# Output projection phase: moving the RMS-norm sum of squares from a VectorE reduction into accumulating TensorE matmuls

A Trainium2 kernel in raw Bass, reviewed for correctness before it was run.

## The reference

~~~python
import math
import jax, jax.numpy as jnp
from jax import lax
import numpy as np
D_MODEL = 1024
BATCH = 1
SEQ = 2048
DEPTH = 1
DEC_BATCH = 8
DEC_SEQ = 1
PAST_LEN = 1024
PAGE_SIZE = 128
DN_HEADS = 4
DN_DK = 128
DN_DV = 128
CONV_W = 4
CHUNK = 64
AT_HEADS = 8
AT_HD = 64
DIL_PAIRS = ((128, 1), (512, 4), (2048, 16))
WIN_MAX = max(w for w, _ in DIL_PAIRS)
BAND_BLK = 128
NUM_BUCKETS = 32
MAX_DIST = 2048
FFN_HIDDEN = -(-8 * D_MODEL // (3 * 256)) * 256
PLE_DIM = 256
RMS_EPS = 1e-6
DN_QK = DN_HEADS * DN_DK
DN_V = DN_HEADS * DN_DV
CONV_CH = 2 * DN_QK + DN_V
AT_W = AT_HEADS * AT_HD
MIX_W = DN_V + AT_W
IN_SPLITS = (CONV_CH, CONV_CH + DN_V, CONV_CH + DN_V + DN_HEADS, CONV_CH + DN_V + 2 * DN_HEADS,
             CONV_CH + DN_V + 2 * DN_HEADS + AT_W, CONV_CH + DN_V + 2 * DN_HEADS + 2 * AT_W)
IN_COLS = CONV_CH + DN_V + 2 * DN_HEADS + 3 * AT_W
kernel_name = 'hybrid_gated_delta_dilated_swa_step'
def rmsnorm(x, g):
    xf = x.astype(jnp.float32)
    y = xf * lax.rsqrt(jnp.mean(xf * xf, axis=-1, keepdims=True) + RMS_EPS)
    return (y * g.astype(jnp.float32)).astype(x.dtype)
def l2norm(x):
    xf = x.astype(jnp.float32)
    return xf * lax.rsqrt(jnp.sum(xf * xf, axis=-1, keepdims=True) + 1e-6)
def t5_bucket(n):
    max_exact = NUM_BUCKETS // 2
    n = np.asarray(n)
    large = max_exact + (np.log(np.maximum(n, 1) / max_exact) / math.log(MAX_DIST / max_exact)
                         * (NUM_BUCKETS - max_exact)).astype(np.int32)
    large = np.minimum(large, NUM_BUCKETS - 1)
    return np.where(n < max_exact, n, large).astype(np.int32)
def pair_bias(rel_bias, d, nw):
    return rel_bias[t5_bucket(np.arange(nw) * d)].T.astype(jnp.float32)
def short_conv(u, ctx, w):
    t = u.shape[1]
    ucat = jnp.concatenate([ctx.astype(u.dtype), u], axis=1)
    out = ucat[:, 0:t] * w[0]
    for i in range(1, CONV_W):
        out = out + ucat[:, i:i + t] * w[i]
    return out, ucat[:, -(CONV_W - 1):]
def gated_delta_chunked(q, k, v, beta, g):
    q, k, v = (t.astype(jnp.float32) for t in (q, k, v))
    B, S, H, DK = q.shape
    DV = v.shape[-1]
    N = S // CHUNK
    def chunks(t):
        return jnp.moveaxis(t.reshape(B, N, CHUNK, H, -1), 3, 2)
    qc, kc, vc = chunks(q), chunks(k), chunks(v)
    bc = jnp.moveaxis(beta.reshape(B, N, CHUNK, H), 3, 2)
    gc = jnp.cumsum(jnp.moveaxis(g.reshape(B, N, CHUNK, H), 3, 2), axis=-1)
    incl = np.tril(np.ones((CHUNK, CHUNK), bool))
    strict = np.tril(np.ones((CHUNK, CHUNK), bool), -1)
    decay = jnp.exp(jnp.where(incl, gc[..., :, None] - gc[..., None, :], -jnp.inf))
    kb = kc * bc[..., None]
    lower = jnp.where(strict, jnp.einsum('bnhid,bnhjd->bnhij', kb, kc) * decay, 0.0)
    a_mat = lower + jnp.eye(CHUNK, dtype=jnp.float32)
    u = lax.linalg.triangular_solve(a_mat, vc * bc[..., None], left_side=True, lower=True)
    w = lax.linalg.triangular_solve(a_mat, kb * jnp.exp(gc)[..., None], left_side=True, lower=True)
    intra = jnp.where(incl, jnp.einsum('bnhid,bnhjd->bnhij', qc, kc) * decay, 0.0)
    q_dec = qc * jnp.exp(gc)[..., None]
    k_dec = kc * jnp.exp(gc[..., -1:] - gc)[..., None]
    g_last = jnp.exp(gc[..., -1])
    def step(state, xs):
        u_i, w_i, q_i, k_i, a_i, gl_i = xs
        v_new = u_i - jnp.einsum('bhcd,bhde->bhce', w_i, state)
        o_i = jnp.einsum('bhcd,bhde->bhce', q_i, state) + jnp.einsum('bhij,bhje->bhie', a_i, v_new)
        state = state * gl_i[..., None, None] + jnp.einsum('bhcd,bhce->bhde', k_i, v_new)
        return state, o_i
    xs = tuple(jnp.moveaxis(t, 1, 0) for t in (u, w, q_dec, k_dec, intra, g_last))
    s_fin, o = lax.scan(step, jnp.zeros((B, H, DK, DV), jnp.float32), xs)
    o = jnp.moveaxis(jnp.moveaxis(o, 0, 1), 2, 3).reshape(B, S, H, DV)
    return o, s_fin
def gated_delta_recurrent(q, k, v, beta, g, state):
    xs = tuple(jnp.moveaxis(t.astype(jnp.float32), 1, 0) for t in (q, k, v, beta, g))
    def step(s, x):
        q_t, k_t, v_t, b_t, g_t = x
        s = s * jnp.exp(g_t)[..., None, None]
        kv = jnp.einsum('bhd,bhde->bhe', k_t, s)
        delta = (v_t - kv) * b_t[..., None]
        s = s + k_t[..., :, None] * delta[..., None, :]
        return s, jnp.einsum('bhd,bhde->bhe', q_t, s)
    s_fin, o = lax.scan(step, state.astype(jnp.float32), xs)
    return jnp.moveaxis(o, 0, 1), s_fin
def merge_by_denominator(outs, lses):
    wts = jax.nn.softmax(jnp.stack(lses, 0), axis=0)
    return jnp.sum(wts[..., None] * jnp.stack(outs, 0), axis=0)
def band_attention_strided(q, k, v, bias, d, nw):
    B, S, H, E = q.shape
    M = S // d
    nb = -(-M // BAND_BLK)
    Mp = nb * BAND_BLK
    def to_blocks(t):
        t = t.reshape(B, M, d, H, E).transpose(0, 2, 1, 3, 4)
        t = jnp.pad(t, ((0, 0), (0, 0), (0, Mp - M), (0, 0), (0, 0)))
        return t.reshape(B, d, nb, BAND_BLK, H, E)
    def with_prev(t):
        prev = jnp.pad(t, ((0, 0), (0, 0), (1, 0), (0, 0), (0, 0), (0, 0)))[:, :, :-1]
        return jnp.concatenate([prev, t], axis=3)
    qb = to_blocks(q)
    kk = with_prev(to_blocks(k))
    vv = with_prev(to_blocks(v))
    rel = BAND_BLK + np.arange(BAND_BLK)[:, None] - np.arange(2 * BAND_BLK)[None, :]
    m_key = (np.arange(nb)[:, None, None] - 1) * BAND_BLK + np.arange(2 * BAND_BLK)[None, None, :]
    valid = (rel >= 0) & (rel < nw) & (m_key >= 0)
    b = bias[:, np.clip(rel, 0, nw - 1)]
    s = jnp.einsum('bdnqhe,bdnkhe->bdnhqk', qb, kk, preferred_element_type=jnp.float32) * (E ** -0.5) + b
    s = jnp.where(valid[:, None], s, -jnp.inf)
    m = jnp.max(s, axis=-1, keepdims=True)
    pr = jnp.exp(s - m)
    den = jnp.sum(pr, axis=-1)
    o = jnp.einsum('bdnhqk,bdnkhe->bdnqhe', pr, vv.astype(jnp.float32)) / jnp.moveaxis(den, -1, -2)[..., None]
    lse = m[..., 0] + jnp.log(den)
    o = o.reshape(B, d, Mp, H, E)[:, :, :M].transpose(0, 2, 1, 3, 4).reshape(B, S, H, E)
    lse = jnp.moveaxis(lse, -1, -2).reshape(B, d, Mp, H)[:, :, :M].transpose(0, 2, 1, 3).reshape(B, S, H)
    return o, lse
def dilated_attention_prompt(q, k, v, rel_bias):
    outs, lses = [], []
    for w, d in DIL_PAIRS:
        nw = w // d + 1
        o, l = band_attention_strided(q, k, v, pair_bias(rel_bias, d, nw), d, nw)
        outs.append(o)
        lses.append(l)
    n_keep = min(WIN_MAX, q.shape[1])
    return merge_by_denominator(outs, lses), k[:, -n_keep:], v[:, -n_keep:]
def dilated_attention_sample(q, k, v, win_k, win_v, rel_bias):
    W = win_k.shape[1]
    T = q.shape[1]
    E = q.shape[-1]
    kc = jnp.concatenate([win_k.astype(k.dtype), k], axis=1)
    vc = jnp.concatenate([win_v.astype(v.dtype), v], axis=1)
    outs, lses = [], []
    for w, d in DIL_PAIRS:
        nw = w // d + 1
        idx = W + np.arange(T)[:, None] - d * np.arange(nw)[None, :]
        valid = idx >= 0
        idx = np.maximum(idx, 0)
        kg = kc[:, idx]
        vg = vc[:, idx]
        s = jnp.einsum('bthe,btjhe->bthj', q, kg, preferred_element_type=jnp.float32) * (E ** -0.5) + pair_bias(rel_bias, d, nw)
        s = jnp.where(valid[:, None, :], s, -jnp.inf)
        m = jnp.max(s, axis=-1, keepdims=True)
        pr = jnp.exp(s - m)
        den = jnp.sum(pr, axis=-1)
        outs.append(jnp.einsum('bthj,btjhe->bthe', pr, vg.astype(jnp.float32)) / den[..., None])
        lses.append(m[..., 0] + jnp.log(den))
    return merge_by_denominator(outs, lses), kc[:, -W:], vc[:, -W:]
def decoder_layer(x, p, state, rel_bias, g_pre_mix, w_in, conv_w, a_log, dt_bias, g_dn_out, w_out, g_post_mix,
                  g_pre_ffn, w_gate_up, w_down, g_post_ffn, w_ple_proj, w_ple_gate, g_ple):
    B, S, _ = x.shape
    h = rmsnorm(x, g_pre_mix)
    proj = h @ w_in
    qkv_dn, z_dn, b_dn, a_dn, q_at, k_at, v_at = jnp.split(proj, IN_SPLITS, axis=-1)
    conv_ctx = jnp.zeros((B, CONV_W - 1, CONV_CH), x.dtype) if state is None else state[0]
    qkv_c, new_conv = short_conv(qkv_dn, conv_ctx, conv_w)
    qkv_c = jax.nn.silu(qkv_c)
    q, k, v = jnp.split(qkv_c, [DN_QK, 2 * DN_QK], axis=-1)
    q = l2norm(q.reshape(B, S, DN_HEADS, DN_DK)) * (DN_DK ** -0.5)
    k = l2norm(k.reshape(B, S, DN_HEADS, DN_DK))
    v = v.reshape(B, S, DN_HEADS, DN_DV)
    beta = jax.nn.sigmoid(b_dn.astype(jnp.float32))
    g = -jnp.exp(a_log.astype(jnp.float32)) * jax.nn.softplus(a_dn.astype(jnp.float32) + dt_bias.astype(jnp.float32))
    if state is None:
        o_dn, new_delta = gated_delta_chunked(q, k, v, beta, g)
    else:
        o_dn, new_delta = gated_delta_recurrent(q, k, v, beta, g, state[1])
    o_dn = rmsnorm(o_dn.astype(x.dtype), g_dn_out) * jax.nn.silu(z_dn.reshape(B, S, DN_HEADS, DN_DV))
    q_at = q_at.reshape(B, S, AT_HEADS, AT_HD)
    k_at = k_at.reshape(B, S, AT_HEADS, AT_HD)
    v_at = v_at.reshape(B, S, AT_HEADS, AT_HD)
    if state is None:
        o_at, new_wk, new_wv = dilated_attention_prompt(q_at, k_at, v_at, rel_bias)
    else:
        o_at, new_wk, new_wv = dilated_attention_sample(q_at, k_at, v_at, state[2], state[3], rel_bias)
    mix = jnp.concatenate([o_dn.reshape(B, S, DN_V), o_at.astype(x.dtype).reshape(B, S, AT_W)], axis=-1) @ w_out
    x = x + rmsnorm(mix, g_post_mix)
    gt, up = jnp.split(rmsnorm(x, g_pre_ffn) @ w_gate_up, 2, axis=-1)
    x = x + rmsnorm((jax.nn.silu(gt) * up) @ w_down, g_post_ffn)
    x = x + rmsnorm(jax.nn.sigmoid(x @ w_ple_gate) * (p.astype(x.dtype) @ w_ple_proj), g_ple)
    return x, new_conv, new_delta, new_wk, new_wv
def setup_inputs(seed: int = 0) -> dict:
    key = jax.random.key(seed)
    ks = jax.random.split(key, 24)
    f32 = jnp.float32
    def nrm(k, shape, s=1.0):
        return jax.random.normal(k, shape, f32) * s
    def gain(k, shape):
        return 1.0 + 0.02 * jax.random.normal(k, shape, f32)
    w_buf = min(WIN_MAX, PAST_LEN)
    dt = jnp.exp(jax.random.uniform(ks[13], (DEPTH, DN_HEADS), f32, math.log(1e-3), math.log(1e-1)))
    return {
        'x_prompt': nrm(ks[0], (BATCH, SEQ, D_MODEL)),
        'x_sample': nrm(ks[1], (DEC_BATCH, DEC_SEQ, D_MODEL)),
        'cache_conv': nrm(ks[2], (DEPTH, DEC_BATCH, CONV_W - 1, CONV_CH)),
        'state_delta': nrm(ks[3], (DEPTH, DEC_BATCH, DN_HEADS, DN_DK, DN_DV), DN_DK ** -0.5),
        'cache_win_k': nrm(ks[4], (DEPTH, DEC_BATCH, w_buf, AT_HEADS, AT_HD)),
        'cache_win_v': nrm(ks[5], (DEPTH, DEC_BATCH, w_buf, AT_HEADS, AT_HD)),
        'p_prompt': nrm(ks[6], (DEPTH, BATCH, SEQ, PLE_DIM)),
        'p_sample': nrm(ks[7], (DEPTH, DEC_BATCH, DEC_SEQ, PLE_DIM)),
        'rel_bias': nrm(ks[8], (NUM_BUCKETS, AT_HEADS), 0.5),
        'g_pre_mix': gain(ks[9], (DEPTH, D_MODEL)),
        'w_in': nrm(ks[10], (DEPTH, D_MODEL, IN_COLS), D_MODEL ** -0.5),
        'conv_w': nrm(ks[11], (DEPTH, CONV_W, CONV_CH), CONV_W ** -0.5),
        'a_log': jnp.log(jax.random.uniform(ks[12], (DEPTH, DN_HEADS), f32, 1.0, 16.0)),
        'dt_bias': dt + jnp.log(-jnp.expm1(-dt)),
        'g_dn_out': gain(ks[14], (DEPTH, DN_DV)),
        'w_out': nrm(ks[15], (DEPTH, MIX_W, D_MODEL), MIX_W ** -0.5),
        'g_post_mix': gain(ks[16], (DEPTH, D_MODEL)),
        'g_pre_ffn': gain(ks[17], (DEPTH, D_MODEL)),
        'w_gate_up': nrm(ks[18], (DEPTH, D_MODEL, 2 * FFN_HIDDEN), D_MODEL ** -0.5),
        'w_down': nrm(ks[19], (DEPTH, FFN_HIDDEN, D_MODEL), FFN_HIDDEN ** -0.5),
        'g_post_ffn': gain(ks[20], (DEPTH, D_MODEL)),
        'w_ple_proj': nrm(ks[21], (DEPTH, PLE_DIM, D_MODEL), PLE_DIM ** -0.5),
        'w_ple_gate': nrm(ks[22], (DEPTH, D_MODEL, D_MODEL), D_MODEL ** -0.5),
        'g_ple': gain(ks[23], (DEPTH, D_MODEL)),
    }
def reference(x_prompt, x_sample, cache_conv, state_delta, cache_win_k, cache_win_v, p_prompt, p_sample,
              rel_bias, g_pre_mix, w_in, conv_w, a_log, dt_bias, g_dn_out, w_out, g_post_mix,
              g_pre_ffn, w_gate_up, w_down, g_post_ffn, w_ple_proj, w_ple_gate, g_ple):
    yp, ys = x_prompt, x_sample
    conv_p, delta_p, wk_p, wv_p = [], [], [], []
    conv_s, delta_s, wk_s, wv_s = [], [], [], []
    for i in range(DEPTH):
        lw = (g_pre_mix[i], w_in[i], conv_w[i], a_log[i], dt_bias[i], g_dn_out[i], w_out[i], g_post_mix[i],
              g_pre_ffn[i], w_gate_up[i], w_down[i], g_post_ffn[i], w_ple_proj[i], w_ple_gate[i], g_ple[i])
        yp, c1, d1, k1, v1 = decoder_layer(yp, p_prompt[i], None, rel_bias, *lw)
        ys, c2, d2, k2, v2 = decoder_layer(
            ys, p_sample[i], (cache_conv[i], state_delta[i], cache_win_k[i], cache_win_v[i]), rel_bias, *lw)
        conv_p.append(c1); delta_p.append(d1); wk_p.append(k1); wv_p.append(v1)
        conv_s.append(c2); delta_s.append(d2); wk_s.append(k2); wv_s.append(v2)
    return (yp, ys, jnp.stack(conv_p), jnp.stack(delta_p), jnp.stack(wk_p), jnp.stack(wv_p),
            jnp.stack(conv_s), jnp.stack(delta_s), jnp.stack(wk_s), jnp.stack(wv_s))
_drawn_inputs = setup_inputs
def setup_inputs(seed=0):
    import zlib
    import numpy as np
    out = dict(_drawn_inputs(seed))
    spreads = {}
    factors = {'g_dn_out': 4.009,
     'g_post_mix': 3.834,
     'g_pre_ffn': 3.762,
     'g_post_ffn': 20.204,
     'g_ple': 25.544}
    for name, (base, spread) in spreads.items():
        noise = np.random.default_rng([zlib.crc32(name.encode()), seed]).standard_normal(out[name].shape)
        drawn = base * np.exp(spread * noise) if base else spread * noise
        out[name] = __import__('jax').numpy.asarray(drawn.astype(out[name].dtype))
    for name, factor in factors.items():
        out[name] = (out[name] * factor).astype(out[name].dtype)
    return out
~~~

## The kernel before

This version passed the check below.

Parts that the change does not touch are left out, as marked.

~~~python
from contextlib import ExitStack
import numpy as np
import concourse.bass as bass
from concourse import mybir
F32 = mybir.dt.float32
F32R = mybir.dt.float32r
ALU = mybir.AluOpType
ACT = mybir.ActivationFunctionType
AX_X = mybir.AxisListType.X
P = 128
D = 1024
S = 2048
NSAMP = 8
TB = 412
NB = 5
TOK = NB * TB
KD = D // P
HEADS, DK = 4, 128
AH, HD = 8, 64
FF = 2816
KF = FF // P
PLE = 256
KP = PLE // P
EPS = 1e-6
BIG = 1e30
DILS = (1, 4, 16)
UROW = AH * HD + 2 * AH
PAST = 1024
def allocators(nc, ctx):
    semaphores = []
    def sbuf(name, shape, dtype):
        return ctx.enter_context(nc.sbuf_tensor(name, shape, dtype))
    def psum(name, shape, dtype):
        return ctx.enter_context(nc.psum_tensor(name, shape, dtype))
    def sem(name):
        semaphores.append(nc.alloc_semaphore(name))
# ... lines 37 to 48 left out
N_DN, N_Z, N_AT = 12, 4, 12
NT = N_DN + N_Z + N_AT
ROW = 2088
SAMP0 = 3 + S
def norm_and_input_projection(nc, t):
    with ExitStack() as ctx:
# ... lines 55 to 107 left out
        BLK = KD * TB
# ... lines 109 to 115 left out
        CONV_COLS = SAMP0 + 4 * NSAMP - 3
# ... lines 117 to 185 left out
        def _(pool):
            pool.memset(ones_mean[:, :], 1.0 / D).then_inc(consts_set, 1)
            pool.memset(eps[:, :], EPS).then_inc(consts_set, 1)
            def split_lo(c, par):
# ... lines 190 to 205 left out
        def _(act):
# ... lines 207 to 213 left out
            def square(b):
                act.wait_ge(x_loaded[b % 2], 16 * (b // 2 + 1))
                if b:
                    act.wait_ge(sums_done, b)
                act.activation(sq, xb[b % 2].rearrange("p k t -> p (k t)"), ACT.Square).then_inc(squares_done, 1)
            square(0)
            for b in range(NB):
                act.wait_ge(means_done, b + 1)
                if b:
                    act.wait_ge(recips_done, b)
                act.activation(std, mean_ps[:, 0:TB], ACT.Sqrt, bias=eps[:, 0:1]).then_inc(roots_done, 1)
                if b + 1 < NB:
                    square(b + 1)
# ... lines 227 to 267 left out
        def _(pe):
            pe.wait_ge(consts_set, 2)
            def mean(b):
                pe.wait_ge(sums_done, b + 1)
                if b:
                    pe.wait_ge(roots_done, b)
                pe.matmul(mean_ps[:, 0:TB], ones_mean[:, :], ssum, start=True, stop=True).then_inc(means_done, 1)
            def project(c, par, read, before):
                pe.wait_ge(w_lo_done, c + 1)
                for b in range(NB):
# ... lines 278 to 284 left out
                    for k in range(KD):
                        w = slice(k * P, (k + 1) * P)
                        mm = hi_lo_products(pe, proj_ps[:, b, 0:TB], w_hi[:, par, w], w_lo[:, par, w],
                                            h_hi[:, k, cols], h_lo[:, k, cols], k == 0, k == KD - 1)
                    mm.then_inc(proj_done, 1)
            mean(0)
            mean(1)
# ... lines 292 to 307 left out
        def _(dve):
            dve.wait_ge(const_loaded, 32)
            def add_squares(b):
                dve.wait_ge(squares_done, b + 1)
                if b:
                    dve.wait_ge(means_done, b)
                dve.tensor_reduce(ssum, sq.rearrange("p (k t) -> p t k", k=KD), AX_X, ALU.add).then_inc(sums_done, 1)
            add_squares(0)
            for b in range(NB):
                dve.wait_ge(roots_done, b + 1)
                dve.reciprocal(rstd, std).then_inc(recips_done, 1)
                dve.wait_ge(recips_done, b + 1)
                for k in range(KD):
                    m = dve.scalar_tensor_tensor(xb[b % 2][:, k, :], xb[b % 2][:, k, :], gain[:, k:k + 1], rstd,
# ... lines 322 to 379 left out
CH = P
NC = S // CH
LEVELS = 7
C_IDENT, C_TRIU, C_TRIL, C_LEVEL = 0, 1, 2, 3
# ... lines 384 to 403 left out
def delta_and_attention(nc, t):
    with ExitStack() as ctx:
# ... lines 406 to 429 left out
        B = sbuf("pb_B", [P, LEVELS, C4], F32)
# ... lines 431 to 465 left out
        SCORES, TURNS, OUTPUT = 4, 6, 7
        UNITS = len(DILS)
        STEPS = 4 * UNITS
# ... lines 469 to 542 left out
        def _(pool):
            pool.memset(ones_mean[:, :], 1.0 / DK).then_inc(consts_set, 1)
            pool.memset(eps[:, :], EPS).then_inc(consts_set, 1)
            pool.memset(S_[:, :], 0.0).then_inc(consts_set, 1)
# ... lines 547 to 675 left out
        def _(pe):
# ... lines 677 to 745 left out
            def chunk(c, par, more=True):
# ... lines 747 to 835 left out
                pe.wait_ge(s_upd, c + 2)
                pe.matmul(bank(3), ones_mean[:, :], osq[:, :], start=True, stop=True).then_inc(msq_done, 1)
                slot(c, par, 13)
            norms(0)
# ... lines 840 to 846 left out
        def _(dve):
# ... lines 848 to 854 left out
            dtb_all = dtb[:, :].rearrange("p (o h) -> p o h", o=1).broadcast_to([P, NC, HEADS])
            dve.tensor_tensor(g[:, :, :], lt[:, :, 32:36], dtb_all, ALU.add).then_inc(g_steps, 1)
            dve.wait_ge(beta_done, 5)
            dve.scalar_tensor_tensor(g[:, :, :], g[:, :, :], 0.0, gtmp[:, :, :], ALU.max, ALU.add).then_inc(g_steps, 1)
            dve.tensor_scalar(alog[:, :], alog[:, :], -1.0, None, ALU.mult).then_inc(g_steps, 1)
            dve.wait_ge(g_steps, 3)
# ... lines 861 to 868 left out
            def slot(c, par, jj, j):
                if j < STEPS:
# ... lines 871 to 881 left out
                    dve.scalar_tensor_tensor(keys_seen(s[:, j % 2, :], j), keys_seen(bank(SCORES + j % 2), j), HD ** -0.5,
                                             table[:, hs[0]:hs[0] + 3:2, :], ALU.mult, ALU.add).then_inc(biased, 1)
                    dve.wait_ge(biased, c * STEPS + (j + 1))
                    nm = AH * HD + hs[0]
# ... lines 886 to 899 left out
            def chunk(c, par, jj, first=False):
# ... lines 901 to 951 left out
                dve.wait_ge(s1_done, c + 1)
                dve.tensor_tensor(S_[:, :], S_[:, :], bank(3), ALU.add).then_inc(s_upd, 1)
                slot(c, par, jj, 12)
                slot(c, par, jj, 13)
# ... lines 956 to 961 left out
QB = S // P
FLAT = P * 384
# ... lines 964 to 1003 left out
HB = HEADS * NSAMP
NBH = NSAMP * AH
PADS = TOK - S
# ... lines 1007 to 1009 left out
def bias_and_delta_samples(nc, t):
    with ExitStack() as ctx:
# ... lines 1012 to 1083 left out
        def _(act):
            act.wait_ge(loaded, 128)
            act.wait_ge(consts_set, 3)
            act.activation(sq[:, :], dn[:, 0:2 * HB], ACT.Square).then_inc(squares, 1)
            act.wait_ge(norms, 1)
            act.activation(root[:, :], ps[:, 0, 0:2 * HB], ACT.Sqrt, bias=eps[:, 0:1]).then_inc(roots, 1)
# ... lines 1090 to 1104 left out
        def _(pe):
# ... lines 1106 to 1108 left out
            pe.wait_ge(squares, 1)
            pe.matmul(ps[:, 0, 0:2 * HB], ones[:, :], sq[:, :], start=True, stop=True).then_inc(norms, 1)
            pe.wait_ge(products, 1)
            pe.matmul(ps[:, 1, 0:HB], ones[:, :], kq_prod[:, :], start=True, stop=True).then_inc(dots, 1)
# ... lines 1113 to 1125 left out
        def _(dve):
            set_bias_ones(dve)
            dve.wait_ge(loaded, 128)
            dve.wait_ge(consts_set, 3)
            dve.tensor_tensor(by_head(a_log_in), by_head(a_log_in), per_head_all(dtb), ALU.add).then_inc(a_ready, 1)
            copy_bias_rows(dve)
            dve.wait_ge(roots, 1)
# ... lines 1133 to 1141 left out
            dve.wait_ge(ln_done, 1)
            dve.scalar_tensor_tensor(soft[:, :], a_log_in[:, :], 0.0, soft[:, :], ALU.max, ALU.add).then_inc(soft_done, 1)
            dve.wait_ge(soft_done, 1)
            dve.wait_ge(rate_neg, 1)
# ... lines 1146 to 1162 left out
            dve.wait_ge(o_scaled, 1)
            dve.tensor_tensor(o[:, :], o[:, :], osq[:, :], ALU.add).then_inc(o_done, 1)
            dve.wait_ge(scaled, 1)
            for c in range(HB):
                if c % 4 == 0:
                    dve.wait_ge(spread, c // 4 + 1)
                dve.scalar_tensor_tensor(new_state[:, c, :], ps[:, 4 + c // 4 % 4, c % 4 * P:(c % 4 + 1) * P],
                                         kq[:, c, 0:1], new_state[:, c, :], ALU.mult, ALU.add).then_inc(state_done, 1)
            dve.wait_ge(o_roots, 1)
            dve.reciprocal(oroot[:, :], oroot[:, :]).then_inc(o_recips, 1)
# ... lines 1173 to 1177 left out
def attention_samples(t, sbuf, ps, sem):
    NV = len(DILS)
    KEYS = (P, P, PAST // DILS[2])
    FIRST = (0, P, 2 * P)
    SELF = sum(KEYS)
    KC = NSAMP * AH * HD
# ... lines 1184 to 1315 left out
    def vector_program(dve):
        dve.wait_ge(spread_copied, NSAMP)
        dve.wait_ge(keys_loaded, 16 * NV)
        for v in (1, 2, 0):
# ... lines 1320 to 1323 left out
            else:
                dve.wait_ge(first_times_q, 1)
            dve.tensor_reduce(cols[0:KEYS[v], v, :], kv.rearrange("p (c e) -> p c e", e=HD), AX_X, ALU.add).then_inc(cols_done, 1)
        dve.wait_ge(self_dots, 1)
        dve.wait_ge(cols_turned, NV)
        for v in range(NV):
            dve.scalar_tensor_tensor(s[:, FIRST[v]:FIRST[v] + KEYS[v]], ps[0:NBH, 3, FIRST[v]:FIRST[v] + KEYS[v]],
                                     HD ** -0.5, bias[:, v, P - KEYS[v]:P], ALU.mult, ALU.add).then_inc(s_done, 1)
        dve.scalar_tensor_tensor(s[:, SELF:SELF + 1], ps[0:NBH, 2, 0:1], HD ** -0.5, bias[:, 0, P:P + 1],
                                 ALU.mult, ALU.add).then_inc(s_done, 1)
        dve.wait_ge(s_done, NV + 1)
        dve.tensor_reduce(negmax[:, :], s[:, :], AX_X, ALU.max, negate=True).then_inc(max_done, 1)
        dve.wait_ge(e_done, 1)
        dve.scalar_tensor_tensor(den[:, :], e[:, SELF:SELF + 1], NV - 1.0, den[:, :], ALU.mult, ALU.add).then_inc(den_done, 1)
        dve.wait_ge(den_done, 1)
        dve.reciprocal(den[:, :], den[:, :]).then_inc(recip_done, 1)
# ... lines 1340 to 1354 left out
        for half in range(2):
            rows_ = slice(half * HD, (half + 1) * HD)
            dve.tensor_tensor(out[rows_, :, 0:NSAMP], own[rows_, :, :], of_head(6, half), ALU.add).then_inc(out_done, 1)
    starts = (gpsimd_start, scalar_start, tensor_start, vector_start)
    return load_program, load_keys, load_values, store_program, starts, (gpsimd_program, scalar_program, tensor_program, vector_program)
def merge_and_attend_samples(nc, t):
    with ExitStack() as ctx:
        sbuf, psum, sem = allocators(nc, ctx)
        NV = len(DILS)
        NP = QB // 2
# ... lines 1365 to 1417 left out
        def _(dve):
            def step(i, par):
# ... lines 1420 to 1438 left out
                for tile in range(2):
                    m = dve.tensor_reduce(total[:, tile, :], parts[:, tile].rearrange("p v h -> p h v"), AX_X, ALU.add)
                m.then_inc(total_done, 1)
                dve.wait_ge(total_done, i + 1)
# ... lines 1443 to 1482 left out
        def _(act):
            def take(i, par, first=False):
                act.wait_ge(turned, i + 1)
                if not first:
                    act.wait_ge(stored[par], i * 8 - par * 8)
                for tile in range(2):
# ... lines 1489 to 1500 left out
            with act.Fori(1, NP // 2 - 1) as j:
                exponents(2 * j + 1, 1)
                take(2 * j, 0)
                exponents(2 * j + 2, 0)
                take(2 * j + 1, 1)
            exponents(NP - 1, 1)
            take(NP - 2, 0)
            take(NP - 1, 1)
            act_samples(act)
def blocks(engine, step):
    step(0, 0, True)
    with engine.Fori(1, (NB + 1) // 2) as j:
        step(2 * j - 1, 1, False)
        step(2 * j, 0, False)
def output_projection(nc, t):
    with ExitStack() as ctx:
        sbuf, psum, sem = allocators(nc, ctx)
        w_raw = sbuf("pc_w", [P, 2, KD * P], F32)
        w_hi = sbuf("pc_whi", [P, KD, KD * P], F32R)
        w_lo = sbuf("pc_wlo", [P, KD, KD * P], F32R)
        mix = sbuf("pc_mix", [P, KD, TB], F32)
        mix_hi = sbuf("pc_mixhi", [P, 2, KD, TB], F32R)
        mix_lo = sbuf("pc_mixlo", [P, 2, KD, TB], F32R)
        x = sbuf("pc_x", [P, 2, KD, TB], F32)
        out = sbuf("pc_out", [P, 2, KD, TB], F32)
        sq = sbuf("pc_sq", [P, KD, TB], F32)
        ssum = sbuf("pc_ssum", [P, TB], F32)
        rstd = sbuf("pc_rstd", [P, TB], F32)
        gains = sbuf("pc_gains", [P, 2, KD], F32)
        eps = sbuf("pc_eps", [P, 1], F32)
        ones_mean = sbuf("pc_ones", [P, P], F32)
        prod_ps = psum("pc_prod", [P, 7, 512], F32)
        mean_ps = psum("pc_mean", [P, 512], F32)
        gains_loaded = sem("pc_gains_loaded")
        consts_set = sem("pc_consts_set")
        w_loaded = (sem("pc_w_loaded0"), sem("pc_w_loaded1"))
        w_hi_done = sem("pc_w_hi_done")
        w_lo_done = sem("pc_w_lo_done")
        mix_loaded = sem("pc_mix_loaded")
        mix_hi_done = sem("pc_mix_hi_done")
        mix_lo_done = sem("pc_mix_lo_done")
        x_loaded = (sem("pc_x_loaded0"), sem("pc_x_loaded1"))
        prod_done = sem("pc_prod_done")
        bank_read = sem("pc_bank_read")
        squares_done = sem("pc_squares_done")
        sums_done = sem("pc_sums_done")
        means_done = sem("pc_means_done")
        roots_done = sem("pc_roots_done")
        recips_done = sem("pc_recips_done")
        scaled_done = sem("pc_scaled_done")
        x1_done = sem("pc_x1_done")
        h2_done = sem("pc_h2_done")
        stored = (sem("pc_stored0"), sem("pc_stored1"))
        block = ctx.enter_context(nc.Block())
        @block.sync
        def _(sp):
            sp.dma_start(gains[:, 0, :], t["g_post_mix"]).then_inc(gains_loaded, 16)
            sp.dma_start(gains[:, 1, :], t["g_pre_ffn"]).then_inc(gains_loaded, 16)
            def load_w(j, par):
                if not isinstance(j, int):
                    sp.wait_ge(w_lo_done, j - 1)
                sp.dma_start(w_raw[:, par, :], t["w_out"][j]).then_inc(w_loaded[par], 16)
            def load_mix(b):
                sp.wait_ge(mix_lo_done, b)
                sp.dma_start(mix[:, :, :], t["mix"].rearrange("k p t -> p k t")[:, :, bass.ds(b * TB, TB)]
                             ).then_inc(mix_loaded, 16)
            def load_x(b, par):
                sp.dma_start(x[:, par], t["xT"][b]).then_inc(x_loaded[par], 16)
            load_mix(0)
            load_w(0, 0)
            load_w(1, 1)
            with sp.Fori(1, KD // 2) as j:
                load_w(2 * j, 0)
                load_w(2 * j + 1, 1)
            load_x(0, 0)
            load_mix(1)
            load_x(1, 1)
            def finish(b, par):
                sp.wait_ge(x1_done, b + 1)
                sp.dma_start(t["x1"][b], x[:, par]).then_inc(stored[par], 16)
                sp.wait_ge(h2_done, b + 1)
                sp.dma_start(t["h2"][b], out[:, par]).then_inc(stored[par], 16)
            def block_io(b, par):
                load_mix(b + 2)
                finish(b, par)
                sp.wait_ge(stored[par], landed(b, par, 2))
                load_x(b + 2, par)
            for b in range(NB - 2):
                block_io(b, b % 2)
            for b in range(NB - 2, NB):
                finish(b, b % 2)
            for par in range(2):
                sp.wait_ge(stored[par], 32 * ((NB + 1 - par) // 2))
        @block.gpsimd
        def _(pool):
            pool.memset(ones_mean[:, :], 1.0 / D).then_inc(consts_set, 1)
            pool.memset(eps[:, :], EPS).then_inc(consts_set, 1)
            def split_mix(b, par, first):
                pool.wait_ge(mix_hi_done, b + 1)
                pool.tensor_tensor(mix_lo[:, par], mix[:, :, :], mix_hi[:, par].bitcast(F32),
                                   ALU.subtract).then_inc(mix_lo_done, 1)
            def split_w(j, par):
                pool.wait_ge(w_hi_done, j + 1)
                pool.tensor_tensor(w_lo[:, bass.ds(j, 1), :], w_raw[:, par:par + 1, :],
                                   w_hi[:, bass.ds(j, 1), :].bitcast(F32), ALU.subtract).then_inc(w_lo_done, 1)
            split_mix(0, 0, True)
            for_pairs(pool, KD, split_w)
            with pool.Fori(1, (NB + 1) // 2) as j:
                split_mix(2 * j - 1, 1, False)
                split_mix(2 * j, 0, False)
        @block.scalar
        def _(act):
            act.wait_ge(consts_set, 2)
            def split_mix(b, par):
                act.wait_ge(mix_loaded, 16 * b + 16)
                if not isinstance(b, int):
                    act.wait_ge(prod_done, b * KD - KD)
                act.activation(mix_hi[:, par], mix[:, :, :], ACT.Copy).then_inc(mix_hi_done, 1)
            def split_w(j, par):
                act.wait_ge(w_loaded[par], landed(j, par))
                act.activation(w_hi[:, bass.ds(j, 1), :], w_raw[:, par:par + 1, :], ACT.Copy).then_inc(w_hi_done, 1)
            split_mix(0, 0)
            for_pairs(act, KD, split_w)
            def block_work(b, par):
                if not isinstance(b, int):
                    act.wait_ge(stored[par], landed(b, par, 2) - 32)
                for j in range(KD):
                    act.wait_ge(prod_done, b * KD + (j + 1))
                    act.activation(out[:, par, j, :], prod_ps[:, j % 7, 0:TB], ACT.Copy).then_inc(bank_read, 1)
                act.wait_ge(bank_read, b * KD + KD)
                act.activation(sq[:, :, :], out[:, par], ACT.Square).then_inc(squares_done, 1)
                act.wait_ge(means_done, 2 * b + 1)
                act.activation(ssum[:, :], mean_ps[:, 0:TB], ACT.Sqrt, bias=eps[:, 0:1]).then_inc(roots_done, 1)
                act.wait_ge(x1_done, b + 1)
                act.activation(sq[:, :, :], x[:, par], ACT.Square).then_inc(squares_done, 1)
                act.wait_ge(means_done, 2 * b + 2)
                act.activation(ssum[:, :], mean_ps[:, 0:TB], ACT.Sqrt, bias=eps[:, 0:1]).then_inc(roots_done, 1)
            split_mix(1, 1)
            block_work(0, 0)
            with act.Fori(1, NB // 2) as j:
                split_mix(2 * j, 0)
                block_work(2 * j - 1, 1)
                split_mix(2 * j + 1, 1)
                block_work(2 * j, 0)
            split_mix(NB - 1, 0)
            act.wait_ge(stored[1], 32)
            block_work(NB - 2, 1)
            act.wait_ge(stored[0], 64)
            block_work(NB - 1, 0)
        @block.tensor
        def _(pe):
            pe.wait_ge(consts_set, 2)
            def mean(n):
                pe.wait_ge(sums_done, n + 1)
                pe.matmul(mean_ps[:, 0:TB], ones_mean[:, :], ssum[:, :], start=True, stop=True).then_inc(means_done, 1)
            def block_products(b, par, first):
                pe.wait_ge(mix_lo_done, b + 1)
                for j in range(KD):
                    if first:
                        pe.wait_ge(w_lo_done, j + 1)
                    if not first and j == 2:
                        mean(2 * b - 2)
                    if not first and j == 7:
                        mean(2 * b - 1)
                    if j == 7:
                        pe.wait_ge(bank_read, b * KD + 1)
                    elif not first:
                        pe.wait_ge(bank_read, b * KD + (j - 7 if j else 0))
                    for k in range(KD):
                        w = slice(k * P, (k + 1) * P)
                        mm = hi_lo_products(pe, prod_ps[:, j % 7, 0:TB], w_hi[:, j, w], w_lo[:, j, w],
                                            mix_hi[:, par, k, :], mix_lo[:, par, k, :], k == 0, k == KD - 1)
                    mm.then_inc(prod_done, 1)
            blocks(pe, block_products)
            mean(2 * NB - 2)
            mean(2 * NB - 1)
        @block.vector
        def _(dve):
            dve.wait_ge(gains_loaded, 32)
            def rms(n):
                dve.wait_ge(squares_done, n + 1)
                dve.tensor_reduce(ssum[:, :], sq[:, :, :].rearrange("p k t -> p t k"), AX_X, ALU.add).then_inc(sums_done, 1)
                dve.wait_ge(roots_done, n + 1)
                dve.reciprocal(rstd[:, :], ssum[:, :]).then_inc(recips_done, 1)
                dve.wait_ge(recips_done, n + 1)
            def norms(b, par, first):
                rms(2 * b)
                for k in range(KD):
                    m = dve.scalar_tensor_tensor(out[:, par, k, :], out[:, par, k, :], gains[:, 0, k:k + 1],
                                                 rstd[:, :], ALU.mult, ALU.mult)
                m.then_inc(scaled_done, 1)
                dve.wait_ge(x_loaded[par], landed(b, par))
                dve.wait_ge(scaled_done, b + 1)
                dve.tensor_tensor(x[:, par], x[:, par], out[:, par], ALU.add).then_inc(x1_done, 1)
                rms(2 * b + 1)
                for k in range(KD):
                    m = dve.scalar_tensor_tensor(out[:, par, k, :], x[:, par, k, :], gains[:, 1, k:k + 1],
                                                 rstd[:, :], ALU.mult, ALU.mult)
                m.then_inc(h2_done, 1)
            blocks(dve, norms)
def wait_at_least(engine, semaphore, value):
    if not isinstance(value, int) or value > 0:
        engine.wait_ge(semaphore, value)
def gate_and_up(nc, t, shifted):
    with ExitStack() as ctx:
        sbuf, psum, sem = allocators(nc, ctx)
        h_hi = sbuf("pd_h_hi", [P, KD, TOK], F32R)
        h_lo = sbuf("pd_h_lo", [P, KD, TOK], F32R)
        h_raw = sbuf("pd_h", [P, 2, KD, TB], F32)
        w_raw = sbuf("pd_w", [P, 2, KD * P], F32)
        w_hi = sbuf("pd_whi", [P, 2, KD * P], F32R)
        w_lo = sbuf("pd_wlo", [P, 2, KD * P], F32R)
        gate = sbuf("pd_gate", [P, TOK], F32)
        act_row = sbuf("pd_act", [P, TOK], F32)
        prod_ps = psum("pd_prod", [P, NB, 512], F32)
        h_loaded = (sem("pd_h_loaded0"), sem("pd_h_loaded1"))
        h_hi_done = sem("pd_h_hi_done")
        h_lo_done = sem("pd_h_lo_done")
        w_loaded = (sem("pd_w_loaded0"), sem("pd_w_loaded1"))
        w_hi_done = sem("pd_w_hi_done")
        w_lo_done = sem("pd_w_lo_done")
        prod_done = sem("pd_prod_done")
        gates_done = sem("pd_gates_done")
        acts_done = sem("pd_acts_done")
        stored = sem("pd_stored")
        block = ctx.enter_context(nc.Block())
        @block.sync
        def _(sp):
            def load_w(c, par):
                sp.dma_start(w_raw[:, par, :], t["w_gate_up"][c]).then_inc(w_loaded[par], 16)
            load_w(0, 0)
            for b in range(NB):
# ... lines 1733 to 1764 left out
        def _(act):
            def split_hi(c, par):
                act.wait_ge(w_loaded[par], landed(c, par))
                if not isinstance(c, int) or c >= 2:
                    act.wait_ge(prod_done, (c - 1) * NB)
                act.activation(w_hi[:, par, :], w_raw[:, par, :], ACT.Copy).then_inc(w_hi_done, 1)
# ... lines 1771 to 1788 left out
        def _(pe):
            def project(c, par, read, count, waited):
                pe.wait_ge(w_lo_done, c + 1)
                for b in range(NB):
# ... lines 1793 to 1797 left out
                    for k in range(KD):
                        w = slice(k * P, (k + 1) * P)
                        mm = hi_lo_products(pe, prod_ps[:, b, 0:TB], w_hi[:, par, w], w_lo[:, par, w],
                                            h_hi[:, k, cols], h_lo[:, k, cols], k == 0, k == KD - 1)
                    mm.then_inc(prod_done, 1)
            project(0, 0, None, 0, False)
            project(1, 1, gates_done, 0, True)
# ... lines 1805 to 1825 left out
KH = KF // 2
def down_projection(nc, t):
    with ExitStack() as ctx:
# ... lines 1829 to 1836 left out
        out = sbuf("pe_out", [P, KD, TB], F32)
        sq = sbuf("pe_sq", [P, KD, TB], F32)
        ssum = sbuf("pe_ssum", [P, TB], F32)
        rstd = sbuf("pe_rstd", [P, TB], F32)
        gain = sbuf("pe_gain", [P, KD], F32)
        eps = sbuf("pe_eps", [P, 1], F32)
        ones_mean = sbuf("pe_ones", [P, P], F32)
        prod_ps = psum("pe_prod", [P, 4, 512], F32)
        mean_ps = psum("pe_mean", [P, 512], F32)
        gain_loaded = sem("pe_gain_loaded")
        consts_set = sem("pe_consts_set")
# ... lines 1848 to 1857 left out
        bank_read = sem("pe_bank_read")
        squares_done = sem("pe_squares_done")
        sums_done = sem("pe_sums_done")
        means_done = sem("pe_means_done")
        roots_done = sem("pe_roots_done")
        recips_done = sem("pe_recips_done")
        scaled_done = sem("pe_scaled_done")
        x2_done = sem("pe_x2_done")
# ... lines 1866 to 1868 left out
        def _(sp):
# ... lines 1870 to 1881 left out
            def block_io(b, more):
                for j in range(KD if more else KD - 1):
# ... lines 1884 to 1887 left out
                    if j == 4:
                        if not isinstance(b, int) or b:
                            store_x2(b - 1)
                            sp.wait_ge(stored, b * 16)
# ... lines 1892 to 1902 left out
        def _(pool):
            pool.memset(ones_mean[:, :], 1.0 / D).then_inc(consts_set, 1)
            pool.memset(eps[:, :], EPS).then_inc(consts_set, 1)
            with pool.Fori(0, KD * NB // 2) as m:
# ... lines 1907 to 1911 left out
        def _(act):
# ... lines 1913 to 1926 left out
            def block_work(b, more):
                for j in range(KD):
                    if more or j < KD - 1:
                        split_w(b * KD + (j + 1), 0, j + 1)
                        split_w(b * KD + (j + 1), 1, j + 1)
# ... lines 1932 to 1937 left out
                act.wait_ge(bank_read, b * KD + KD)
                act.activation(sq[:, :, :], out[:, :, :], ACT.Square).then_inc(squares_done, 1)
                act.wait_ge(means_done, b + 1)
                act.activation(ssum[:, :], mean_ps[:, 0:TB], ACT.Sqrt, bias=eps[:, 0:1]).then_inc(roots_done, 1)
            split_w(0, 0, 0)
            split_w(0, 1, 0)
# ... lines 1944 to 1949 left out
        def _(pe):
            pe.wait_ge(consts_set, 2)
            def mean(b):
                pe.wait_ge(sums_done, b + 1)
                pe.matmul(mean_ps[:, 0:TB], ones_mean[:, :], ssum[:, :], start=True, stop=True).then_inc(means_done, 1)
            def block_products(b):
                for j in range(KD):
                    if j == 1 and not isinstance(b, int):
                        mean(b - 1)
                    wait_at_least(pe, bank_read, b * KD + (j - 3))
                    for k in range(KF):
# ... lines 1961 to 1965 left out
                        w = slice(k % KH * P, (k % KH + 1) * P)
                        mm = hi_lo_products(pe, prod_ps[:, j % 4, 0:TB], w_hi[:, q, w], w_lo[:, q, w],
                                            a_hi[:, k, :], a_lo[:, k, :], k == 0, k == KF - 1)
                        if k == KH - 1:
                            mm.then_inc(w_half_read, 1)
                        if j == KD - 1 and k % 2 and k < KF - 1:
                            mm.then_inc(a_read, 1)
                    mm.then_inc(prod_done, 1)
            block_products(0)
            with pe.Fori(1, NB) as b:
# ... lines 1976 to 1978 left out
        def _(dve):
# ... lines 1980 to 1986 left out
            def norm(b):
                dve.wait_ge(squares_done, b + 1)
                dve.tensor_reduce(ssum[:, :], sq[:, :, :].rearrange("p k t -> p t k"), AX_X, ALU.add).then_inc(sums_done, 1)
                dve.wait_ge(roots_done, b + 1)
                dve.reciprocal(rstd[:, :], ssum[:, :]).then_inc(recips_done, 1)
                dve.wait_ge(recips_done, b + 1)
                for k in range(KD):
                    m = dve.scalar_tensor_tensor(out[:, k, :], out[:, k, :], gain[:, k:k + 1], rstd[:, :],
# ... lines 1995 to 1997 left out
                dve.wait_ge(scaled_done, b + 1)
                dve.tensor_tensor(x[:, :, :], x[:, :, :], out[:, :, :], ALU.add).then_inc(x2_done, 1)
            split_a(0)
            with dve.Fori(0, NB - 1) as b:
# ... lines 2002 to 2004 left out
def embedding_gate(nc, t):
    with ExitStack() as ctx:
# ... lines 2007 to 2018 left out
        gated = sbuf("pf_gated", [P, 2, KD, TB], F32)
        sq = sbuf("pf_sq", [P, KD, TB], F32)
        ssum = sbuf("pf_ssum", [P, TB], F32)
        rstd = sbuf("pf_rstd", [P, TB], F32)
        gain = sbuf("pf_gain", [P, KD], F32)
        eps = sbuf("pf_eps", [P, 1], F32)
        ones_mean = sbuf("pf_ones", [P, P], F32)
        proj_ps = psum("pf_proj", [P, 4, 512], F32)
        gate_ps = psum("pf_gate", [P, 2, 512], F32)
# ... lines 2028 to 2054 left out
        WEIGHTS = ((wp_hi, wp_lo), (wg_hi, wg_lo))
        AHEAD = 4
# ... lines 2057 to 2087 left out
        def _(pool):
            pool.memset(ones_mean[:, :], 1.0 / D).then_inc(consts_set, 1)
            pool.memset(eps[:, :], EPS).then_inc(consts_set, 1)
            def split_block(b, par):
                pool.wait_ge(p_hi_done, b + 1)
                pool.tensor_tensor(p_lo[:, :, :], p_raw[:, :, :], p_hi[:, :, :].bitcast(F32), ALU.subtract).then_inc(p_lo_done, 1)
                for k in range(0, KD, 2):
                    pool.wait_ge(x_hi_done, b * KD + (k + 1))
                    pool.tensor_tensor(x_lo[:, k, :], x[:, par, k, :], x_hi[:, k, :].bitcast(F32),
                                       ALU.subtract).then_inc(x_lo_even_done, 1)
            def add(b, par):
                pool.wait_ge(scaled_done, b + 1)
                pool.wait_ge(x_lo_odd_done, b * (KD // 2) + KD // 2)
                pool.tensor_tensor(x[:, par], x[:, par], gated[:, par], ALU.add).then_inc(y_done, 1)
            split_block(0, 0)
            with pool.Fori(0, NB // 2) as j:
# ... lines 2104 to 2109 left out
        def _(act):
# ... lines 2111 to 2122 left out
            def block_work(b, par, more):
# ... lines 2124 to 2132 left out
                act.wait_ge(gated_done, b * KD + KD)
                act.activation(sq[:, :, :], gated[:, par], ACT.Square).then_inc(squares_done, 1)
                act.wait_ge(means_done, b + 1)
                act.activation(ssum[:, :], mean_ps[:, 0:TB], ACT.Sqrt, bias=eps[:, 0:1]).then_inc(roots_done, 1)
            def split_w(j):
                for kind, (hi, _) in enumerate(WEIGHTS):
# ... lines 2139 to 2150 left out
        def _(pe):
            pe.wait_ge(consts_set, 2)
            LEAD = 2
            def mean(b):
                pe.wait_ge(sums_done, b + 1)
                pe.matmul(mean_ps[:, 0:TB], ones_mean[:, :], ssum[:, :], start=True, stop=True).then_inc(means_done, 1)
            def project(b, j, first):
                if first:
                    pe.wait_ge(w_lo_done, 2 * j + 1)
                wait_at_least(pe, gated_done, b * KD + (j - 3))
                for k in range(KP):
                    w = slice(k * P, (k + 1) * P)
                    mm = hi_lo_products(pe, proj_ps[:, j % 4, 0:TB], wp_hi[:, j, w], wp_lo[:, j, w],
                                        p_hi[:, k, :], p_lo[:, k, :], k == 0, k == KP - 1)
                mm.then_inc(proj_done, 1)
            def block_products(b, par, first):
                pe.wait_ge(p_lo_done, b + 1)
                for j in range(LEAD):
                    project(b, j, first)
                for j in range(KD):
# ... lines 2171 to 2177 left out
                    for k in range(KD):
# ... lines 2179 to 2183 left out
                        if j == KD - 1 and k < KD - 1:
                            mm.then_inc(x_read, 1)
                    mm.then_inc(gate_done, 1)
            blocks(pe, block_products)
            mean(NB - 1)
        @block.vector
        def _(dve):
# ... lines 2191 to 2201 left out
            def block_work(b, par, more):
                for j in range(KD):
# ... lines 2204 to 2209 left out
                    dve.tensor_tensor(gated[:, par, j, :], proj_ps[:, j % 4, 0:TB], gated[:, par, j, :],
                                      ALU.mult).then_inc(gated_done, 1)
                dve.wait_ge(squares_done, b + 1)
                dve.tensor_reduce(ssum[:, :], sq[:, :, :].rearrange("p k t -> p t k"), AX_X, ALU.add).then_inc(sums_done, 1)
                dve.wait_ge(roots_done, b + 1)
                dve.reciprocal(rstd[:, :], ssum[:, :]).then_inc(recips_done, 1)
                dve.wait_ge(recips_done, b + 1)
                for k in range(KD):
                    m = dve.scalar_tensor_tensor(gated[:, par, k, :], gated[:, par, k, :], gain[:, k:k + 1],
# ... lines 2219 to 2234 left out
SCRATCH = {"dn": (12, P, S), "dn_samp": (12, P, NSAMP), "z": (4, P, TOK), "at4": (12, P, S), "at16": (12, P, S),
           "ba": (36, TOK), "bias_flat": (len(DILS), AH, FLAT), "U": (len(DILS), S, UROW), "mix": (KD, P, TOK),
           "x1": (NB, P, KD, TB), "h2": (NB, P, KD, TB), "a": (KF, P, TOK), "x2": (NB, P, KD, TB)}
RESULTS = {"y": (NB, P, KD, TB), "at": (12, P, TOK), "conv_tail": (12, P, 3), "conv_samp": (12, P, NSAMP, 3),
           "delta": (HEADS, P, P), "new_state": (NSAMP, HEADS, P, P),
           "new_cache_k": (NSAMP, PAST, AH * HD), "new_cache_v": (NSAMP, PAST, AH * HD)}
def build(nc, t):
    for name, shape in SCRATCH.items():
        t[name] = nc.dram_tensor("scratch_" + name, list(shape), F32, kind="Internal").ap()
    with nc.semaphore("caches_shifted") as shifted:
# ... lines 2245 to 2297 left out
def kernel(**inputs):
# ... lines 2299 to 2302 left out
    for name, a in layouts({n: np.asarray(a) for n, a in inputs.items()}).items():
        arrays["in_" + name] = np.ascontiguousarray(a)
        t[name] = nc.dram_tensor("in_" + name, list(a.shape), F32, kind="ExternalInput").ap()
    for name, shape in RESULTS.items():
        t[name] = nc.dram_tensor("out_" + name, list(shape), F32, kind="ExternalOutput").ap()
# ... lines 2308 to 2320 left out
~~~

## The change

The two RMS norms of each token block no longer reduce `sq` over its eight 128-row slices on VectorE. TensorE multiplies the ones/D matrix with each slice and accumulates all eight products in `mean_ps`, which gives the mean square directly and takes a long strided reduction off VectorE. The `sums_done` semaphore goes away. A wait on `recips_done` in ScalarE and one on `h2_done` in VectorE supply the ordering that the reduction used to give for `ssum` and `rstd`.

~~~diff
--- before.py
+++ after.py
@@ -1542,9 +1542,8 @@
         x_loaded = (sem("pc_x_loaded0"), sem("pc_x_loaded1"))
         prod_done = sem("pc_prod_done")
         bank_read = sem("pc_bank_read")
         squares_done = sem("pc_squares_done")
-        sums_done = sem("pc_sums_done")
         means_done = sem("pc_means_done")
         roots_done = sem("pc_roots_done")
         recips_done = sem("pc_recips_done")
         scaled_done = sem("pc_scaled_done")
@@ -1629,8 +1628,10 @@
                     act.activation(out[:, par, j, :], prod_ps[:, j % 7, 0:TB], ACT.Copy).then_inc(bank_read, 1)
                 act.wait_ge(bank_read, b * KD + KD)
                 act.activation(sq[:, :, :], out[:, par], ACT.Square).then_inc(squares_done, 1)
                 act.wait_ge(means_done, 2 * b + 1)
+                if not isinstance(b, int) or b:
+                    act.wait_ge(recips_done, 2 * b)
                 act.activation(ssum[:, :], mean_ps[:, 0:TB], ACT.Sqrt, bias=eps[:, 0:1]).then_inc(roots_done, 1)
                 act.wait_ge(x1_done, b + 1)
                 act.activation(sq[:, :, :], x[:, par], ACT.Square).then_inc(squares_done, 1)
                 act.wait_ge(means_done, 2 * b + 2)
@@ -1650,10 +1651,12 @@
         @block.tensor
         def _(pe):
             pe.wait_ge(consts_set, 2)
             def mean(n):
-                pe.wait_ge(sums_done, n + 1)
-                pe.matmul(mean_ps[:, 0:TB], ones_mean[:, :], ssum[:, :], start=True, stop=True).then_inc(means_done, 1)
+                pe.wait_ge(squares_done, n + 1)
+                for k in range(KD):
+                    mm = pe.matmul(mean_ps[:, 0:TB], ones_mean[:, :], sq[:, k, :], start=k == 0, stop=k == KD - 1)
+                mm.then_inc(means_done, 1)
             def block_products(b, par, first):
                 pe.wait_ge(mix_lo_done, b + 1)
                 for j in range(KD):
                     if first:
@@ -1677,14 +1680,14 @@
         @block.vector
         def _(dve):
             dve.wait_ge(gains_loaded, 32)
             def rms(n):
-                dve.wait_ge(squares_done, n + 1)
-                dve.tensor_reduce(ssum[:, :], sq[:, :, :].rearrange("p k t -> p t k"), AX_X, ALU.add).then_inc(sums_done, 1)
                 dve.wait_ge(roots_done, n + 1)
                 dve.reciprocal(rstd[:, :], ssum[:, :]).then_inc(recips_done, 1)
                 dve.wait_ge(recips_done, n + 1)
             def norms(b, par, first):
+                if not first:
+                    dve.wait_ge(h2_done, b)
                 rms(2 * b)
                 for k in range(KD):
                     m = dve.scalar_tensor_tensor(out[:, par, k, :], out[:, par, k, :], gains[:, 0, k:k + 1],
                                                  rstd[:, :], ALU.mult, ALU.mult)
~~~

## The check

The check is the build for the chip, then a run in the instruction-level simulator with its race detector on. The run must end, and the outputs must be finite and agree with the reference within bounds. The ways it can end:

A. it passes
B. a data race: two accesses to the same memory (SBUF, PSUM or DRAM) that nothing orders, a PSUM bank conflict among them
C. a semaphore race: a wait that different increments can meet, or an increment or clear that is not ordered with a wait and can change what the wait sees
D. deadlock or hang: instructions wait on each other for ever, whether the build finds the cycle, the simulator stops, or the run times out
E. NaN or inf turns up in an output or on the way
F. wrong values: finite, but they differ from the reference by more than the check allows
G. a read of memory that was never written or still holds another tile's data, or an access out of bounds
H. the build refuses the kernel: no space, an operand or instruction that the hardware rules do not allow, or a check of the builder such as low-precision accumulation
I. the chip stops the program with an error

## The review, before the run

Let n = 2b for the first norm of block b and n = 2b+1 for the second. NB is 5, so n runs 0 to 9.

**`sq`.** ScalarE writes it and now only TensorE reads it.
- RAW: `pe.wait_ge(squares_done, n + 1)`. Square n is the (n+1)-th increment.
- WAR: before Square 2b+1, ScalarE passes `act.wait_ge(means_done, 2 * b + 1)`. Before the next block's Square it has passed `2 * b + 2`. The increment sits on the last of the eight matmuls, so all eight reads are over.

**`mean_ps`.** TensorE writes it and ScalarE's Sqrt reads it.
- RAW goes through `means_done`.
- For odd n, Sqrt 2b gives `roots_done`, VectorE then gives `x1_done`, ScalarE waits on that before Square 2b+1, and TensorE waits on the Square. The chain is explicit.
- For even n the old route through VectorE's `roots_done` wait and `sums_done` is gone. Now Sqrt 2b-1 precedes the block's copies and Square 2b on ScalarE, and Square 2b waits on `bank_read` from those copies. This rests on in-order completion within one engine. The passing version relied on the same thing, with one increment after eight `scalar_tensor_tensor` instructions (`m.then_inc(h2_done, 1)`) releasing a DMA of all eight slices. This edge deserves the least trust.

**`ssum`.** ScalarE writes it and VectorE's reciprocal reads it.
- Sqrt 2b+1 follows `x1_done` b+1, which follows reciprocal 2b.
- Sqrt 2b needs reciprocal 2b-1, the 2b-th increment. The added `act.wait_ge(recips_done, 2 * b)` has exactly that value: 2, 4, 6, 8 for b = 1 to 4. Block 0 correctly skips it, and the integer calls with b = 3 and 4 take it.

**`rstd`.** The reduction used to separate block b-1's last reads from the next reciprocal. `dve.wait_ge(h2_done, b)` replaces that, with b increments made by then. Within a block, the `scaled_done` wait separates the reads from the second reciprocal. `blocks` passes `first=True` only for b = 0.

**`out` and `x`.**
- VectorE no longer waits on `squares_done`, but `roots_done` carries it: Square, mean, Sqrt, VectorE.
- The in-place scale of `out` therefore follows the Square's read, and the copies are complete through the `bank_read` wait.
- `load_x` still follows both stores, and `h2_done` follows the Square's read of `x`.

**PSUM groups.** `prod_ps` takes seven banks and `mean_ps` the eighth. As the Trainium skill's page on PSUM states, a first matmul clears the written-bits of its own bank only. The mean calls fall between product groups. `start` is set only at k = 0 and `stop` at k = 7. N is 412, within one bank.

**Deadlock.**
- In block b at j = 2, TensorE waits for Square 2b-2. That needs all eight copies of block b-1, and those products are already issued.
- At j = 7 it waits for Square 2b-1. That needs `x1_done` b, which needs Sqrt 2b-2, which needs the mean issued at j = 2. Products 2 to 6 need at most `bank_read` 8b-1, already reached.
- The subsequent `bank_read` 8b+1 comes from ScalarE's next block, which starts once mean 2b-1 is done.
- `recips_done` 2b needs `roots_done` 2b, which ScalarE issued earlier. `h2_done` b is VectorE's own earlier work.
- The tail calls mean 8 and mean 9 complete the ten.

**Semaphores.** Each touched semaphore has one incrementing engine, and for `squares_done` the next increment depends on the prior wait having passed: Square n+1 needs `means_done` n+1. No use of `sums_done` remains in this function. The values stay affine in the loop variable, as existing waits are.

**Build and numerics.** Operands remain fp32, as the earlier mean matmul was. `sq[:, k, :]` is contiguous [128, 412]. 1/1024 is an exact power of two, and only the summation order changes. No uninitialised read arises: all of `sq` is written before each mean.

Chances: A 94%, B 2.5%, C 0.7%, D 0.8%, E 0.3%, F 0.7%, G 0.3%, H 0.5%, I 0.2%.

Forecast: A

## The result

The version passed the check. It also gave the right result on a Trainium2 chip.

## An earlier try

An earlier version of this change failed with a data race:

~~~text
RaceCondition: Single-core race (core 0)
WRITE(pc_rstd) without proper synchronization with prior op READ(pc_rstd) which is DVE instruction #1388, but this WRITE is only synchronized with DVE instructions through #1380.
Prior Instruction I-8249 : DVE TensorScalarPtr out=[dt.float32@pc_out_set+2884:[[6592, 128], [1, 412]]] in=[dt.float32@pc_x_set+2884:[[6592, 128], [1, 412]], dt.float32@pc_gains_set+15:[[16, 128], [1, 1]], dt.float32@pc_rstd_set:[[412, 128], [1, 412]]] op0=AluOpType.mult reverse0=False op1=AluOpType.mult reverse1=False apply_transpose=False is_tensor_scalar_addr=False is_scalar_tensor_tensor=True is_tensor_tensor_scan=False negate_second_output=False  update:S[pc_h2_done]++1
Current Instruction I-8264 : DVE Reciprocal wait:S[pc_roots_done]>=R[DVE_tmp_8261] out=[dt.float32@pc_rstd_set:[[412, 128], [1, 412]]] in=[dt.float32@pc_ssum_set:[[412, 128], [1, 412]]]  update:S[pc_recips_done]++1
~~~

From that version to this one:

~~~diff
--- before.py
+++ after.py
@@ -1679,18 +1679,20 @@
             mean(2 * NB - 1)
         @block.vector
         def _(dve):
             dve.wait_ge(gains_loaded, 32)
             def rms(n):
                 dve.wait_ge(roots_done, n + 1)
                 dve.reciprocal(rstd[:, :], ssum[:, :]).then_inc(recips_done, 1)
                 dve.wait_ge(recips_done, n + 1)
             def norms(b, par, first):
+                if not first:
+                    dve.wait_ge(h2_done, b)
                 rms(2 * b)
                 for k in range(KD):
                     m = dve.scalar_tensor_tensor(out[:, par, k, :], out[:, par, k, :], gains[:, 0, k:k + 1],
                                                  rstd[:, :], ALU.mult, ALU.mult)
                 m.then_inc(scaled_done, 1)
                 dve.wait_ge(x_loaded[par], landed(b, par))
                 dve.wait_ge(scaled_done, b + 1)
                 dve.tensor_tensor(x[:, par], x[:, par], out[:, par], ALU.add).then_inc(x1_done, 1)
                 rms(2 * b + 1)
~~~

## Which parts matter

Each of these was run through the same check:

- the change without its part at lines 1546 to 1546 (from `sums_done = sem("pc_sums_done")`) of the kernel before: passed the check

## Why

The removed VectorE reduction did more than sum. It waited on `squares_done` and raised `sums_done`. A reciprocal was therefore preceded by a round trip: VectorE to TensorE through `sums_done`, to ScalarE through `means_done`, and back through `roots_done`. All earlier VectorE work was covered by that trip. Deleting it removed edges on `rstd`, `ssum` and `mean_ps`.

**`rstd`, where the earlier try failed.** The tool names a Reciprocal writing `pc_rstd` against a read by a `scalar_tensor_tensor`.
- The read has output offset 2884 = 7·412, which is `par` 0 and k = 7. Its gains offset is 15, which is `gains[:, 1, 7]`, and it updates `pc_h2_done`. It is therefore the last instruction of an `h2` loop.
- The Reciprocal was known to follow VectorE work only through #1380, and the read is #1388. The gap of 8 equals KD, the length of that loop.
- The reciprocal did wait on `roots_done`. But Sqrt 2b now depends on the Square and the eight matmuls, and neither needs VectorE to have finished block b-1's `h2` loop.

The line `dve.wait_ge(h2_done, b)` closes this. `h2_done` rises once per block, so b increments mean that every block before b is finished. Block 0 needs no wait. The earlier try and this version differ only in that line and its `if not first:` guard, so these runs decide that the check needs this ordering. Within a block, `dve.wait_ge(scaled_done, b + 1)` already separates the first loop's reads from the second reciprocal.

**`ssum`.** Sqrt 2b overwrites what reciprocal 2b-1 reads.
- `x1_done` of block b-1 comes before that reciprocal, and the Square and matmul chain no longer passes through VectorE.
- `act.wait_ge(recips_done, 2 * b)` asks for exactly the first 2b reciprocals. A count one lower would leave reciprocal 2b-1 uncovered. That slip, and the change without this wait, were not run; the earlier try already had the wait.
- For odd n, `act.wait_ge(x1_done, b + 1)` follows reciprocal 2b.

**`mean_ps`.** Mean 2b overwrites the bank that Sqrt 2b-1 reads.
- Sqrt 2b-1 precedes block b's copies in ScalarE's code.
- Square 2b follows `act.wait_ge(bank_read, b * KD + KD)`, and TensorE then waits with `pe.wait_ge(squares_done, n + 1)`.
- The race text counts an engine's instructions "through" a number, so an increment from a copy covers the Sqrt before it. The passing run accepts this edge.

**`sq`.** The increment `mm.then_inc(means_done, 1)` stands after the loop over k, so ScalarE's next Square waits until all eight slices are read. An increment on the first matmul would have freed `sq` too early (not run).

**Accumulation.** `start=k == 0, stop=k == KD - 1` makes one group of eight products. On a chip, starting at every k would have left the last slice alone in the bank (not run). `prod_ps` is seven banks and `mean_ps` the eighth, so no other group's start touches it. The products are fp32 with weight 1/1024, as the single mean product was before.

**Progress.** In block b, mean 2b-2 stands before the j = 2 products. It needs block b-1's eight copies, whose products were issued earlier. Mean 2b-1 stands before the j = 7 wait for `bank_read` 8b+1, which ScalarE can reach only after that mean.

**The declaration.** Keeping the `sums_done` declaration also passed, so removing it is only tidying.

The runs do not show whether the `recips_done` wait is needed. That rests on the code alone.

## On a chip

The right result on a Trainium2 chip was shown for this version only; the earlier try has no chip run, so whether its `rstd` overwrite would give wrong values there is not settled. The Trainium skill's page on VectorE perf modes measures stale same-engine reads after writes when no semaphore stands between them, but it gives no such measurement for a write after a read, which is the case here.

## The review in hindsight

The forecast of a pass was right. The deciding step is the `rstd` paragraph: "The reduction used to separate block b-1's last reads from the next reciprocal. `dve.wait_ge(h2_done, b)` replaces that, with b increments made by then." The earlier try's race shows that this was an edge on which the change stood or fell.

One real flaw is the ranking. The review gave "the least trust" to `mean_ps` for even n and treated `rstd` briefly. The `mean_ps` edge has a wait on `bank_read` from instructions later than Sqrt 2b-1. For b up to 3, TensorE also waits at j = 0 of block b+1 on all of block b's copies, before mean 2b is issued, and the review did not use that. Of the edges that the reduction used to give, one on `rstd` and one on `ssum` now depended wholly on newly written lines. For `ssum` the review gave the correct counts but did not say that nothing else orders the pair.

## What to carry to other kernels

When an instruction is removed, list what its wait and its increment ordered for every buffer nearby, not only for its own operands. Here a deleted reduction had also kept one block's reads of `rstd` ahead of the next block's reciprocal. Here the race detector wanted a semaphore although both accesses were on VectorE, so check a scratch tile that is reused across loop trips for a wait on its last reader. When one matmul becomes an accumulating group, put the increment on the last one, set `start` on the first only, and check that no other group starts in the same bank while this one is open.
